# A change to a kernel

A Trainium2 kernel in raw Bass. Each change is traced through the code before it is run; then its result is given, and at the end why.

## The inputs

From the reference program:

~~~python
D_MODEL = 1024
BATCH = 1
SEQ = 256
DEPTH = 2
N_MIXERS = 2
N_ATTN_LAYERS = (DEPTH + 1) // 2
N_SSM_LAYERS = DEPTH // 2
HEAD_DIM = 64
N_HEADS = D_MODEL // (2 * HEAD_DIM)
Q_BLOCK = 128
REL_BUCKETS = 32
REL_MAX_DIST = 128
GROUP_CH = 16
GROUPS = D_MODEL // GROUP_CH
SSM_STATE = 64
SSM_CHUNK = 128
D_FF = 2816
FFN_RESIDUAL = 0.5
PLE_DIM = 256
N_NORMS = 8
RMS_EPS = 1e-6
NEG_INF = -1e30
DEPTH_2 = 1
N_Q_HEADS = 8
N_KV_HEADS = 2
WINDOW = 128
ATT_BLOCK = 128
N_BUCKETS = 32
MAX_DISTANCE = 128
REC_HEADS = 4
REC_KEY_DIM = 128
REC_VAL_DIM = 128
REC_CHUNK = 64
EPS = 1e-6
ATT_Q_W = N_Q_HEADS * HEAD_DIM
ATT_KV_W = N_KV_HEADS * HEAD_DIM
REC_K_W = REC_HEADS * REC_KEY_DIM
REC_V_W = REC_HEADS * REC_VAL_DIM
IN_W = ATT_Q_W + 2 * ATT_KV_W + 2 * REC_K_W + 2 * REC_V_W + 2 * D_MODEL
_drawn_inputs = setup_inputs
def setup_inputs(seed=0):
    out = dict(first_inputs(seed))
    for name, value in second_inputs(seed + 1).items():
        if name != "x":
            out[name + "_2"] = value
    return out
def setup_inputs(seed=0):
    import zlib
    import numpy as np
    out = dict(_drawn_inputs(seed))
    spreads = {}
    factors = {'ssm_lam_re': 64.0,
     'ssm_b_re': 2.856,
     'ssm_b_im': 2.865,
     'ssm_c_re': 2.846,
     'ssm_c_im': 2.875,
     'ssm_b_glu': 8.0,
     'rel_bias_2': 3.139,
     'norm_ffn1_2': 6.564,
     'norm_mix_2': 4.636,
     'attn_sinks_2': 64.0,
     'rec_norm_2': 34.198,
     'norm_ffn2_2': 6.859,
     'norm_ple_2': 64.0,
     'w_ple_gate_2': 2.921}
    for name, (base, spread) in spreads.items():
        noise = np.random.default_rng([zlib.crc32(name.encode()), seed]).standard_normal(out[name].shape)
        drawn = base * np.exp(spread * noise) if base else spread * noise
        out[name] = __import__('jax').numpy.asarray(drawn.astype(out[name].dtype))
    for name, factor in factors.items():
        out[name] = (out[name] * factor).astype(out[name].dtype)
    return out
~~~

## The kernel

This version passes the check below. Parts that the changes do not touch are left out, as marked.

~~~python
import math
from contextlib import ExitStack
import numpy as np
import concourse.bass as bass
from concourse import mybir
D = 1024
S = 256
FF = 2816
NF = FF // 128
U = 2048
HU = U // 2
NRAW = 4
NSPLIT = 4
AHEAD = 3
T = 2
NC = S // T
NG = 23
NROW = 2
MAGIC = 12582912.0
TWO_PI = 6.2831850051879883
class I:
    @staticmethod
    def tensor_tensor(*a, **k):
        return lambda e: e.tensor_tensor(*a, **k)
    @staticmethod
    def tensor_scalar(*a, **k):
        return lambda e: e.tensor_scalar(*a, **k)
    @staticmethod
    def scalar_tensor_tensor(*a, **k):
        return lambda e: e.scalar_tensor_tensor(*a, **k)
    @staticmethod
    def tensor_copy(*a, **k):
        return lambda e: e.tensor_copy(*a, **k)
    @staticmethod
    def tensor_reduce(*a, **k):
        return lambda e: e.tensor_reduce(*a, **k)
    @staticmethod
    def tensor_tensor_scan(*a, **k):
        return lambda e: e.tensor_tensor_scan(*a, **k)
    @staticmethod
    def reciprocal(*a, **k):
        return lambda e: e.reciprocal(*a, **k)
    @staticmethod
    def memset(*a, **k):
        return lambda e: e.memset(*a, **k)
    @staticmethod
    def activation(*a, **k):
        return lambda e: e.activation(*a, **k)
    @staticmethod
    def matmul(*a, **k):
        return lambda e: e.matmul(*a, **k)
    @staticmethod
    def transpose(*a, **k):
        return lambda e: e.transpose(*a, **k)
class Queue:
    def __init__(self, sem):
        self.sem, self.count, self.ops, self.seen = sem, 0, [], {}
    def wait(self, *toks):
        for sem, value in toks:
            if self.seen.get(id(sem), 0) < value:
                self.seen[id(sem)] = value
                self.ops.append(lambda e, s=sem, v=value: e.wait_ge(s, v))
    def do(self, op, *toks):
        self.wait(*toks)
        self.count += 1
        self.ops.append(lambda e: op(e).then_inc(self.sem, 1))
        return (self.sem, self.count)
    def link(self, op, *toks):
        return self.do(op, *toks, (self.sem, self.count))
    def quiet(self, op):
        self.ops.append(op)
    def run(self, e):
        for op in self.ops:
            op(e)
def program(nc, w, rows, cols, pT, b1c, ssm_s, ssm_b, ssm_c, oh, iot, idn, eo, x, out, scr):
    f32, f32r, i32 = mybir.dt.float32, mybir.dt.float32r, mybir.dt.int32
    ALU, ACT, AX = mybir.AluOpType, mybir.ActivationFunctionType, mybir.AxisListType
    MUL, ADD, SUB, MAX = ALU.mult, ALU.add, ALU.subtract, ALU.max
    ctx = ExitStack()
    with ctx:
        def sb(name, shape, dt=f32):
            return ctx.enter_context(nc.sbuf_tensor(name, shape, dt))
        def sem(name):
            return ctx.enter_context(nc.semaphore(name))
# ... lines 85 to 87 left out
        X = sb("X", [128, 2, D])
        xn = sb("xn", [128, 2, D])
        xhi = sb("xhi", [128, 8, S], f32r)
        xlo = sb("xlo", [128, 8, S], f32r)
        hhi = sb("hhi", [128, 4, S], f32r)
        hlo = sb("hlo", [128, 4, S], f32r)
# ... lines 94 to 96 left out
        phi = sb("phi", [128, 2, S], f32r)
        plo = sb("plo", [128, 2, S], f32r)
# ... lines 99 to 102 left out
        SW = 21248
        SC = sb("SC", [128, SW])
        PS = ctx.enter_context(nc.psum_tensor("PS", [128, 8, 512], f32))
        V, A, G, PE, SP = (Queue(sem(n)) for n in ("s_dve", "s_act", "s_pool", "s_pe", "s_sp"))
        s_raw = [sem(f"s_raw{i}") for i in range(NRAW)]
        s_g = [sem(f"s_g{i}") for i in range(NROW)]
        s_out = sem("s_out")
        small = [0]
        def load(dst, src, *toks, q=SP, **kw):
            s = sem(f"s_ld{small[0]}")
            small[0] += 1
            q.wait(*toks)
            q.quiet(lambda e: e.dma_start(dst, src, **kw).then_inc(s, 16))
            return (s, 16)
        n_units = w.shape[0]
        n_half = 2 * n_units
        lo_tok = {}
        pe_done = {}
        loaded = [0]
        split_n = [0]
        def load_unit(u):
            slot = u % NRAW
            if u >= NRAW:
                SP.wait(lo_tok[2 * (u - NRAW) + 1])
            SP.quiet(lambda e: e.dma_start(raw[:, slot, :], w[u]).then_inc(s_raw[slot], 16))
        def split(v):
            u, half, slot = v // 2, v % 2, v % NSPLIT
            src = raw[:, u % NRAW, half * HU:(half + 1) * HU]
            hi, lo = whi[:, slot, :], wlo[:, slot, :]
            there = (s_raw[u % NRAW], 16 * (u // NRAW + 1))
            free = [pe_done[v - NSPLIT]] if v >= NSPLIT else []
            t = A.do(I.activation(hi, src, ACT.Copy), there, *free)
            lo_tok[v] = V.do(I.tensor_tensor(lo, src, hi.bitcast(f32), SUB), t)
            if half and u + NRAW < n_units:
                load_unit(u + NRAW)
        def use(v):
            while split_n[0] <= min(v + AHEAD, n_half - 1):
                split(split_n[0])
                split_n[0] += 1
            PE.wait(lo_tok[v])
            return whi[:, v % NSPLIT, :], wlo[:, v % NSPLIT, :]
        vn = [0]
        def next_half():
            v = vn[0]
            vn[0] += 1
            return (v, *use(v))
        def mm(o, l, r, start, stop):
            PE.quiet(I.matmul(o, l, r, start=start, stop=stop))
        def mm_t(o, l, r, start, stop):
            return PE.do(I.matmul(o, l, r, start=start, stop=stop))
        bf = [[] for _ in range(8)]
        fillers = []
        def fill(n=1):
            for _ in range(n):
                while fillers:
                    try:
                        next(fillers[0])
                        break
                    except StopIteration:
                        fillers.pop(0)
        def drain():
            while fillers:
                fill()
        gn = [0]
        g_free = {}
        g_order = list(range(NG))
        def load_row(i):
            slot = i % NROW
            if i >= NROW:
                SP.wait(g_free[i - NROW])
            SP.quiet(lambda e: e.dma_start(gr[:, slot, :], rows[g_order[i]:g_order[i] + 1, :].to_broadcast([128, D]))
                     .then_inc(s_g[slot], 16))
        def row():
            i = gn[0]
            gn[0] += 1
            return gr[:, i % NROW, :], (s_g[i % NROW], 16 * (i // NROW + 1)), i
        def row_done(i, tok):
            g_free[i] = tok
            if i + NROW < NG:
                load_row(i + NROW)
        stc = [0]
        def stat(n=1):
            stc[0] += n
            assert stc[0] <= 640
            return st[:, stc[0] - n:stc[0]]
        t_id = load(idt[:, :], idn)
        t_x = [load(X[:, h, :], x[0, 128 * h:128 * h + 128, :]) for h in range(2)]
        t_b1 = load(b1t[:, :], b1c)
        t_ct = load(ct[:, :], cols)
        for i in range(NROW):
            load_row(i)
        for u in range(NRAW):
            load_unit(u)
        mh = stat(16)
        t_mh = G.do(I.memset(mh, -0.5))
        def rstd(ss, n, width, tok):
            ms, r = stat(n), stat(n)
            t = G.do(I.tensor_scalar(ms, ss, 1.0 / width, 1e-6, MUL, ADD), *tok)
            t = G.do(I.tensor_tensor(r, ms, mh[:, 0:n], ALU.pow), t, t_mh)
            return r, t
        xt = list(t_x)
        xn_free = [[], []]
        xT_free = []
        xT_tok = []
        def transposed(h, banks, xt_in):
            for kq in range(2):
                b = banks[kq]
                PE.wait(*bf[b], t_id, xt_in)
                for i in range(4):
                    o, a = PS[:, b, 128 * i:128 * i + 128], xn[:, h, 128 * (4 * kq + i):128 * (4 * kq + i) + 128]
                    if i < 3:
                        PE.quiet(I.transpose(o, a, idt[:, :]))
                    else:
                        t = PE.do(I.transpose(o, a, idt[:, :]))
                xn_free[h] = [t]
                p = PS[:, b, :].rearrange("p (k t) -> p k t", k=4)
                hi = xhi[:, 4 * kq:4 * kq + 4, 128 * h:128 * h + 128]
                lo = xlo[:, 4 * kq:4 * kq + 4, 128 * h:128 * h + 128]
                ta = A.do(I.activation(hi, p, ACT.Copy), t, *xT_free)
                tv = V.do(I.tensor_tensor(lo, p, hi.bitcast(f32), SUB), ta)
                bf[b] = [tv]
                xT_tok.append(tv)
        def norm_x():
            g, tg, gi = row()
            xT_tok.clear()
            for h in range(2):
                ss = stat()
                t = A.do(I.activation(xn[:, h, :], X[:, h, :], ACT.Square, accum_out=ss), xt[h], *xn_free[h])
                r, t = rstd(ss, 1, D, [t])
                t = V.do(I.scalar_tensor_tensor(xn[:, h, :], X[:, h, :], r, g, MUL, MUL), t, tg)
                transposed(h, (4 + 2 * h, 5 + 2 * h), t)
            row_done(gi, t)
        def add_normed(y_tok, half_w, y):
            g, tg, gi = row()
            for h in range(2):
                ss = stat()
                src, toks = y(h)
                t = A.do(I.activation(xn[:, h, :], src, ACT.Square, accum_out=ss),
                         *y_tok, *toks, *xn_free[h])
                r, t = rstd(ss, 1, D, [t])
                t = V.do(I.scalar_tensor_tensor(xn[:, h, :], src, r, g, MUL, MUL), t, tg)
                tx = V.do(I.scalar_tensor_tensor(X[:, h, :], xn[:, h, :], half_w, X[:, h, :], MUL, ADD), t, xt[h])
                xt[h] = tx
                xn_free[h] = [tx]
                for b in (2 * h, 2 * h + 1):
                    bf[b] = [t]
            row_done(gi, tx)
        def flat(b):
            return PS[:, b:b + 2, :].rearrange("p a n -> p (a n)")
        def ybank(h):
            return flat(2 * h), []
        def as_half(v, hi, lo, ahi, alo, first, last, base=0, n=D):
            t = None
            for h in range(2):
                l_hi, l_lo = ahi[:, 128 * h:128 * h + 128], alo[:, 128 * h:128 * h + 128]
                for i, (l, r) in enumerate(((l_hi, hi), (l_hi, lo), (l_lo, hi))):
                    for c in range(2):
                        o = PS[:, base + 2 * h + c, :]
                        args = (o, l, r[:, 512 * c:512 * c + 512], first and i == 0, last and i == 2)
                        if h == 1 and i == 2 and c == 1:
                            t = mm_t(*args)
                        else:
                            mm(*args)
            pe_done[v] = t
            return t
        def linear_as(ahi, alo, kts, base=0, toks=()):
            for b in range(base, base + 4):
                PE.wait(*bf[b])
            PE.wait(*toks)
            for k in range(kts):
                v, hi, lo = next_half()
                t = as_half(v, hi, lo, ahi[:, k, :], alo[:, k, :], k == 0, k == kts - 1, base)
                fill()
            return t
        def ws_half(o, k0=0):
            v, hi, lo = next_half()
            hi, lo = (a.rearrange("p (k n) -> p k n", k=8) for a in (hi, lo))
            for k in range(8):
                mm(o, hi[:, k, :], xhi[:, k, :], k == 0, False)
                mm(o, hi[:, k, :], xlo[:, k, :], False, False)
                if k < 7:
                    mm(o, lo[:, k, :], xhi[:, k, :], False, False)
            pe_done[v] = mm_t(o, lo[:, 7, :], xhi[:, 7, :], False, True)
            return pe_done[v]
        h_free = [[] for _ in range(4)]
        sg_free = [[], []]
        hf_free = [[], []]
        def ffn():
            h_tok = {}
            def up(f):
                b = 4 + f % 3
                PE.wait(*bf[b], *xT_tok)
                ws_half(PS[:, b, 0:S])
                t = ws_half(PS[:, b, S:2 * S])
                ts = A.do(I.activation(sg[:, f % 2, :], PS[:, b, 0:S], ACT.Silu), t, *sg_free[f % 2])
                tm = V.do(I.tensor_tensor(hf[:, f % 2, :], PS[:, b, S:2 * S], sg[:, f % 2, :], MUL),
                          ts, *hf_free[f % 2])
                bf[b] = [tm]
                sg_free[f % 2] = [tm]
                th = A.do(I.activation(hhi[:, f % 4, :], hf[:, f % 2, :], ACT.Copy), tm, *h_free[f % 4])
                tl = V.do(I.tensor_tensor(hlo[:, f % 4, :], hf[:, f % 2, :], hhi[:, f % 4, :].bitcast(f32), SUB), th)
                hf_free[f % 2] = [tl]
                h_tok[f] = tl
                fill()
            def down(j):
                for f in (2 * j, 2 * j + 1):
                    v, hi, lo = next_half()
                    if f == 0:
                        for b in range(4):
                            PE.wait(*bf[b])
                    PE.wait(h_tok[f])
                    t = as_half(v, hi, lo, hhi[:, f % 4, :], hlo[:, f % 4, :], f == 0, f == NF - 1)
                    h_free[f % 4] = [t]
                return t
            for j in range(NF // 2):
                up(2 * j)
                up(2 * j + 1)
                if j == NF // 2 - 1:
                    xT_free[:] = [pe_done[vn[0] - 1]]
                if j:
                    down(j - 1)
            return down(NF // 2 - 1)
        def ple(layer, normed):
            prj = SC[:, 0:2 * D].rearrange("p (h n) -> p h n", h=2)
            pr = SC[:, 2 * D:2 * D + 2 * S].rearrange("p (k t) -> p k t", k=2)
            tp = load(pr, pT[layer], *sc_free)
            ta = A.do(I.activation(phi[:, :, :], pr, ACT.Copy), tp, *p_free)
            tv = V.do(I.tensor_tensor(plo[:, :, :], pr, phi[:, :, :].bitcast(f32), SUB), ta)
            t = linear_as(phi, plo, 2, base=4, toks=[tv])
            p_free[:] = [t]
            tc = []
            for h in range(2):
                tc.append(A.do(I.activation(prj[:, h, :], flat(4 + 2 * h), ACT.Copy), t, *sc_free))
                bf[4 + 2 * h] = bf[5 + 2 * h] = [tc[h]]
            norm_x()
            t = linear_as(xhi, xlo, 8, toks=xT_tok)
            xT_free[:] = [t]
            m_tok = []
            for h in range(2):
                ts = A.do(I.activation(xn[:, h, :], flat(2 * h), ACT.Sigmoid), t, *xn_free[h])
                bf[2 * h] = bf[2 * h + 1] = [ts]
                m_tok.append(V.do(I.tensor_tensor(prj[:, h, :], prj[:, h, :], xn[:, h, :], MUL), ts, tc[h]))
                xn_free[h] = [m_tok[h]]
            if normed:
                add_normed([], 1.0, lambda h: (prj[:, h, :], [m_tok[h]]))
            else:
                for h in range(2):
                    xt[h] = V.do(I.tensor_tensor(X[:, h, :], X[:, h, :], prj[:, h, :], ADD), m_tok[h], xt[h])
            sc_free[:] = [xt[0], xt[1]]
        sc_free = []
        p_free = []
        class Cut:
            def __init__(self, at=0):
                self.at = at
            def __call__(self, n):
                self.at += n
                assert self.at <= SW, self.at
                return SC[:, self.at - n:self.at]
        def in128(a):
            return a.rearrange("p (b t) -> p b t", t=128)
        def turned(a):
            return in128(a)[:, :, ::-1]
        def bias_tiles(k, cut, nh, hole):
# ... lines 366 to 370 left out
            t2 = load(ohs[0:32, :], oh, *sc_free)
            PE.wait(*bf[7], t1, t2)
            t = mm_t(PS[0:nh, 7, 0:384], tab[0:32, 0:nh], ohs[0:32, :], True, True)
            t = V.do(I.tensor_copy(vec[0:nh, :], PS[0:nh, 7, 0:384]), t)
# ... lines 375 to 384 left out
        def diff_attention():
# ... lines 386 to 398 left out
            for h in range(8):
                b = 4 + h % 3
                PE.wait(*bf[b], *xT_tok)
                ws_half(PS[:, b, 0:S])
                t = ws_half(PS[:, b, S:2 * S])
                ta = A.do(I.activation(turned(q[:, h, :]), in128(PS[:, b, 0:S]), ACT.Copy, scale=0.125), t, *sc_free)
                tq[h] = A.do(I.activation(kk[:, h, :], PS[:, b, S:2 * S], ACT.Copy), t)
                bf[b] = [tq[h]]
            t = linear_as(xhi, xlo, 8, toks=xT_tok)
            xT_free[:] = [t]
            for h in range(2):
                tvv = A.do(I.activation(vv[:, h, :], flat(2 * h), ACT.Copy), t)
                bf[2 * h] = bf[2 * h + 1] = [tvv]
            pr_free = [[] for _ in range(4)]
            sc_fr = [[] for _ in range(4)]
# ... lines 414 to 418 left out
            for h in range(8):
# ... lines 420 to 446 left out
                pr_free[i0] = pr_free[i1] = [ta[-1]]
                PE.wait(*bf[6], *ta, t_id)
                for c in range(3):
                    o, a = PS[:, 6, 128 * c:128 * c + 128], at[:, h % 2, 128 * c:128 * c + 128]
# ... lines 451 to 453 left out
                bf[6] = [t]
                PE.wait(*bf[7], t, tvv)
                vc = slice(128 * h, 128 * h + 128)
                mm(PS[:, 7, 128:256], aT[:, h % 2, 0:128], vv[:, 0, vc], True, False)
# ... lines 458 to 468 left out
            for c in range(2):
                for h in range(8):
                    vc = slice(128 * h, 128 * h + 128)
                    tn = V.do(I.scalar_tensor_tensor(xn[:, c, vc], o_s[:, c, vc], r[:, 2 * h + c:2 * h + c + 1], g8, MUL, MUL),
                              t, tg8, *xn_free[c])
                transposed(c, (4 + 2 * c, 5 + 2 * c), tn)
            sc_free[:] = [tn, xT_tok[-1], t]
            t = linear_as(xhi, xlo, 8, toks=xT_tok)
            xT_free[:] = [t]
            return t
        ssm = {}
        def small_exp(dst, src, tmp, t):
            kf, r, p = tmp[0:3]
            ki = tmp[3].bitcast(i32)
            t = V.do(I.tensor_scalar(kf, src, 1.4426950408889634, MAGIC, MUL, ADD), t)
            t = V.do(I.tensor_scalar(kf, kf, MAGIC, -126.0, SUB, MAX), t)
            t = V.do(I.tensor_scalar(kf, kf, 127.0, None, ALU.min), t)
            t = V.do(I.scalar_tensor_tensor(r, kf, -0.693145751953125, src, MUL, ADD), t)
            t = V.do(I.scalar_tensor_tensor(r, kf, -1.42860682030941723212e-6, r, MUL, ADD), t)
            c = [1.0 / math.factorial(i) for i in range(9)]
            t = V.do(I.tensor_scalar(p, r, c[8], c[7], MUL, ADD), t)
            for i in range(6, -1, -1):
                t = V.do(I.tensor_tensor(p, p, r, MUL), t)
                t = V.do(I.tensor_scalar(p, p, c[i], None, ADD), t)
            t = V.do(I.tensor_scalar(kf, kf, 127.0, 8388608.0, ADD, MUL), t)
            t = V.do(I.tensor_copy(ki, kf), t)
            return V.do(I.tensor_tensor(dst, p, ki.bitcast(f32), MUL), t)
        def ssm_prep():
# ... lines 497 to 523 left out
            def turns(o, f, t):
                t = ts(o, f, MAGIC, MAGIC, ADD, SUB, t)
                return tt(o, f, o, SUB, t)
# ... lines 527 to 549 left out
            def bc(a):
                return a[:, :, None].to_broadcast([128, 32, 32])
            def cmul(our, oui, xr, xi, zr, zi, toks, last):
                a = tt(our, xr, bc(zr), MUL, *toks)
                b = tt(t1, xi, bc(zi), MUL, *toks, *last)
                a = tt(our, our, t1, SUB, a, b)
                b = tt(oui, xr, bc(zi), MUL, *toks)
                c = tt(t1, xi, bc(zr), MUL, a)
                return [a, tt(oui, oui, t1, ADD, b, c)]
# ... lines 559 to 601 left out
        def s5():
# ... lines 603 to 608 left out
            vr, vi, zr, zi, t1 = (cut(N4) for _ in range(5))
            xr, xi = ([cut(N4) for _ in range(2)] for _ in range(2))
            yy = cut(S)
            pre = ssm["toks"]
            t_io = load(io, iot, *pre)
            tt = lambda o, a, b, op, *k: V.link(I.tensor_tensor(o, a, b, op), *k)
            ts = lambda o, a, s1, s2, o1, o2, *k: V.link(I.tensor_scalar(o, a, s1, s2, o1, o2), *k)
            p4 = lambda a: a.rearrange("p (j n) -> p j n", j=4)
            t_u = []
# ... lines 618 to 638 left out
            for c in range(8):
                i = c % 2
                by = 4 + i
                PE.wait(*bf[0], *bf[1], *bf[2], *bf[3], *bf[by], *t_u, *pre)
                for j in range(4):
                    for k in range(2):
# ... lines 645 to 697 left out
            g1, tg1, gi1 = row()
            g2, tg2, gi2 = row()
            t = linear_as(xhi, xlo, 8, toks=xT_tok)
            z1 = zb[0]
            for h in range(2):
                tz1 = V.link(I.tensor_tensor(z1[:, h, :], flat(2 * h), g1, ADD), t, tg1)
                bf[2 * h] = bf[2 * h + 1] = [tz1]
            row_done(gi1, tz1)
            t = linear_as(xhi, xlo, 8, base=4, toks=xT_tok)
            xT_free[:] = [t]
            m_tok = []
            for h in range(2):
                t2 = V.link(I.tensor_tensor(xn[:, h, :], flat(4 + 2 * h), g2, ADD), t, tg2, *xn_free[h])
                bf[4 + 2 * h] = bf[5 + 2 * h] = [t2]
                t3 = A.do(I.activation(xn[:, h, :], xn[:, h, :], ACT.Sigmoid), t2)
                m_tok.append(V.link(I.tensor_tensor(z1[:, h, :], z1[:, h, :], xn[:, h, :], MUL), t3))
                xn_free[h] = [m_tok[h]]
            row_done(gi2, t2)
            add_normed([], 1.0, lambda h: (z1[:, h, :], [m_tok[h]]))
            sc_free[:] = [xt[0], xt[1]]
        yy2 = sg[:, 0, :]
        yy_free = []
        def mixers():
# ... lines 721 to 745 left out
            def pair_ws():
                b = 4 + pair_ws.n % 3
                pair_ws.n += 1
                PE.wait(*bf[b], *xT_tok)
                ws_half(PS[:, b, 0:S])
                return b, ws_half(PS[:, b, S:2 * S])
# ... lines 752 to 777 left out
            def intra():
                p_free = [[], []]
                tg = t_q
                for s in range(31, -1, -1):
                    i = s % 2
                    n = 32 - s
                    P = c5(pp[i])
# ... lines 785 to 937 left out
            free = [t6, tn, t_a, t_A, *t_s]
            t_sg = []
            for m in range(2):
                t = linear_as(xhi, xlo, 8, toks=xT_tok, base=4 * m)
                for h in range(2):
                    b = 4 * m + 2 * h
                    t_sg.append(A.do(I.activation(sgm[m][:, h, :], flat(b), ACT.Sigmoid), t, *free))
                    bf[b] = bf[b + 1] = [t_sg[-1]]
            xT_free[:] = [t]
# ... lines 947 to 956 left out
            for n in range(8):
# ... lines 958 to 1001 left out
                if n % 2:
# ... lines 1003 to 1005 left out
                    bf[bo] = [tv]
                    t_at[j] = tv
            for h in range(4):
                ta = A.do(I.activation(xhi[:, 4 + h, :], rec[:, h, :], ACT.Copy), *t_re, *xT_free)
                t_r = V.do(I.tensor_tensor(xlo[:, 4 + h, :], rec[:, h, :], xhi[:, 4 + h, :].bitcast(f32), SUB), ta)
            ya = linear_as(xhi[:, 0:4, :], xlo[:, 0:4, :], 4, toks=t_at)
            yb = linear_as(xhi[:, 4:8, :], xlo[:, 4:8, :], 4, base=4, toks=[t_r])
            xT_free[:] = [yb]
            xT_tok.clear()
            for h in range(2):
                t1 = tt(sgm[0][:, h, :], flat(2 * h), sgm[0][:, h, :], MUL, ya, *t_sg)
                t2 = tt(sgm[1][:, h, :], flat(4 + 2 * h), sgm[1][:, h, :], MUL, yb)
                bf[2 * h] = bf[2 * h + 1] = [t1]
                bf[4 + 2 * h] = bf[5 + 2 * h] = [t2]
                t = tt(xn[:, h, :], sgm[0][:, h, :], sgm[1][:, h, :], ADD, t1, t2, *xn_free[h])
                transposed(h, (4 + 2 * h, 5 + 2 * h), t)
            t = linear_as(xhi, xlo, 8, toks=xT_tok)
            xT_free[:] = [t]
            sc_free[:] = [xT_tok[-1], t1, t2]
            for h in range(2):
                xt[h] = tt(X[:, h, :], X[:, h, :], flat(2 * h), ADD, t, xt[h])
                bf[2 * h] = bf[2 * h + 1] = [xt[h]]
        b1snk = sb("snkt", [128, 8])
        lam, le = stat(4), stat(2)
        lv, lp = hf[:, 0, :], hf[:, 1, 0:128]
        tl = load(lv, ssm_s[2].to_broadcast([128, 256]))
        t1 = V.do(I.tensor_tensor(lp[:, 0:64], lv[:, 0:64], lv[:, 64:128], MUL), tl)
        t2 = V.do(I.tensor_tensor(lp[:, 64:128], lv[:, 128:192], lv[:, 192:256], MUL), tl)
        tl = V.do(I.tensor_reduce(lam[:, 0:2], lp.rearrange("p (a b) -> p a b", a=2), AX.X, ADD), t1, t2)
        hf_free[0] = hf_free[1] = [tl]
        tl = A.do(I.activation(le, lam[:, 0:2], ACT.Exp), tl)
        tl = V.do(I.tensor_tensor(lam[:, 2:3], le[:, 0:1], le[:, 1:2], SUB), tl)
        t_lamv = V.do(I.tensor_scalar(lam[:, 3:4], lam[:, 2:3], 0.2, None, ADD), tl)
        lamv = lam[:, 3:4]
        t_snk = load(b1snk[:, :], ssm_s[3].to_broadcast([128, 8]))
        for layer in range(2):
            norm_x()
            if layer == 1:
                fillers.append(ssm_prep())
            t = ffn()
            drain()
            add_normed([t], 0.5, ybank)
            norm_x()
            if layer == 0:
                t = diff_attention()
                add_normed([t], 1.0, ybank)
            else:
                s5()
            norm_x()
            t = ffn()
            add_normed([t], 0.5, ybank)
            ple(layer, True)
        def add_half(t):
            for h in range(2):
                xt[h] = V.do(I.scalar_tensor_tensor(X[:, h, :], flat(2 * h), 0.5, X[:, h, :], MUL, ADD), t, xt[h])
                bf[2 * h] = bf[2 * h + 1] = [xt[h]]
        norm_x()
        add_half(ffn())
        norm_x()
        mixers()
        norm_x()
        add_half(ffn())
        ple(2, False)
        g, tg, gi = row()
        for h in range(2):
            ss = stat()
            t = A.do(I.activation(xn[:, h, :], X[:, h, :], ACT.Square, accum_out=ss), xt[h], *xn_free[h])
            r, t = rstd(ss, 1, D, [t])
            t = V.do(I.scalar_tensor_tensor(xn[:, h, :], X[:, h, :], r, g, MUL, MUL), t, tg)
            SP.wait(t)
            SP.quiet(lambda e, h=h: e.dma_start(out[0, 128 * h:128 * h + 128, :], xn[:, h, :]).then_inc(s_out, 16))
        SP.wait((s_out, 32))
        assert vn[0] == n_half and gn[0] == NG, (vn, n_half, gn)
        block = ctx.enter_context(nc.Block())
        block.sync(SP.run)
        block.gpsimd(G.run)
        block.scalar(A.run)
        block.vector(V.run)
        block.tensor(PE.run)
def pack(i):
    units = []
    def ws(*tiles):
        units.append(np.concatenate([t.reshape(8, 128, 128).transpose(1, 0, 2).reshape(128, HU) for t in tiles], 1))
    def rows_(m, n=1024):
        per = U // n
        k = m.reshape(-1, per, 128, n)
        for j in range(k.shape[0]):
            units.append(k[j].transpose(1, 0, 2).reshape(128, U))
    def ffn(w_in, w_out):
        down = w_out.reshape(NF // 2, 256, D)
        for j in range(NF // 2):
            for f in (2 * j, 2 * j + 1):
                ws(w_in[:, 128 * f:128 * f + 128], w_in[:, FF + 128 * f:FF + 128 * f + 128])
            if j:
                rows_(down[j - 1])
        rows_(down[NF // 2 - 1])
# ... lines 1102 to 1123 left out
    head = lambda h: aq[:, 64 * h:64 * h + 64]
# ... lines 1125 to 1139 left out
def bucket_rows():
    n = np.maximum(255 - np.arange(384), 0)
    nf = np.maximum(n, 1).astype(np.float32)
    large = 16 + (np.log(nf / np.float32(16)) / np.float32(math.log(8)) * np.float32(16)).astype(np.int32)
    b = np.where(n < 16, n, np.minimum(large, 31))
    return (np.arange(32)[:, None] == b[None, :]).astype(np.float32)
# ... lines 1146 to 1169 left out
    def padded(a):
        o = np.zeros((2, 64, 32, 2, 16), np.float32)
        for k in range(2):
            o[k, :, :, k, :] = a.reshape(32, 2, 64, 16)[:, k].transpose(1, 0, 2)
        return o.reshape(128, 32, 32)
# ... lines 1175 to 1185 left out
def kernel(**inputs):
    import concourse.bacc as bacc
    from concourse.bass_utils import run_bass_kernel_spmd
    a = layout(inputs)
    nc = bacc.Bacc("TRN2", target_bir_lowering=False, num_devices=1)
    d = {k: nc.dram_tensor("in_" + k, v.shape, mybir.dt.float32, kind="ExternalInput").ap() for k, v in a.items()}
    out = nc.dram_tensor("out_0", (1, S, D), mybir.dt.float32, kind="ExternalOutput").ap()
    scr = nc.dram_tensor("scratch", (2, 16, 384), mybir.dt.float32).ap()
    program(nc, d["w"], d["rows"], d["cols"], d["pT"], d["b1c"], (d["tab"], d["par"], d["lam"], d["snk"]),
            d["sb"], d["sc"], d["oh"], d["iot"], d["idn"], d["eo"], d["x"], out, scr)
    r = run_bass_kernel_spmd(nc, [{"in_" + k: v for k, v in a.items()}], core_ids=[0])
    return r.results[0]["out_0"]
~~~

## The check

Each version is built for the chip and then run in the instruction-level simulator with its race detector on. The run must end, and the outputs must be finite and agree with the reference within bounds. A version can fail by a data race, a semaphore race, a deadlock, NaN or inf, wrong values, a read of memory that it has not written, or a refusal by the build. The simulator fills memory that was never written with NaN and refuses most reads of bytes that still belong to an earlier tile.

## Change 1, to the kernel above

~~~diff
--- before.py
+++ after.py
@@ -135,17 +135,18 @@
             lo_tok[v] = V.do(I.tensor_tensor(lo, src, hi.bitcast(f32), SUB), t)
             if half and u + NRAW < n_units:
                 load_unit(u + NRAW)
-        def use(v):
-            while split_n[0] <= min(v + AHEAD, n_half - 1):
+        def use(v, now=True):
+            while split_n[0] <= min(v + AHEAD, n_half - 1) and (split_n[0] < NSPLIT or split_n[0] - NSPLIT in pe_done):
                 split(split_n[0])
                 split_n[0] += 1
-            PE.wait(lo_tok[v])
+            if now:
+                PE.wait(lo_tok[v])
             return whi[:, v % NSPLIT, :], wlo[:, v % NSPLIT, :]
         vn = [0]
-        def next_half():
+        def next_half(now=True):
             v = vn[0]
             vn[0] += 1
-            return (v, *use(v))
+            return (v, *use(v, now))
         def mm(o, l, r, start, stop):
             PE.quiet(I.matmul(o, l, r, start=start, stop=stop))
         def mm_t(o, l, r, start, stop):
@@ -185,14 +186,17 @@
             stc[0] += n
             assert stc[0] <= 640
             return st[:, stc[0] - n:stc[0]]
+        t_x = [load(X[:, h, :], x[0, 128 * h:128 * h + 128, :]) for h in range(2)]
         t_id = load(idt[:, :], idn)
-        t_x = [load(X[:, h, :], x[0, 128 * h:128 * h + 128, :]) for h in range(2)]
+        load_row(0)
+        for u in range(2):
+            load_unit(u)
+        for i in range(1, NROW):
+            load_row(i)
+        for u in range(2, NRAW):
+            load_unit(u)
         t_b1 = load(b1t[:, :], b1c)
         t_ct = load(ct[:, :], cols)
-        for i in range(NROW):
-            load_row(i)
-        for u in range(NRAW):
-            load_unit(u)
         mh = stat(16)
         t_mh = G.do(I.memset(mh, -0.5))
         def rstd(ss, n, width, tok):
@@ -222,78 +226,137 @@
                 tv = V.do(I.tensor_tensor(lo, p, hi.bitcast(f32), SUB), ta)
                 bf[b] = [tv]
                 xT_tok.append(tv)
-        def norm_x():
-            g, tg, gi = row()
+        TRB = ((4, 5), (6, 7))
+        def settle(src=None, w=1.0, post=True, hook=None, banks=TRB, make=None):
+            if src and post:
+                g1, tg1, gi1 = row()
+            g2, tg2, gi2 = row()
             xT_tok.clear()
-            for h in range(2):
+            jt = []
+            def half(h):
+                junk = SC[:, SW - 2 * D + D * h:SW - D + D * h]
+                t = None
+                if src:
+                    y, toks, pb = src(h)
+                if src and post:
+                    ss = stat(2)
+                    lo, hi = slice(0, 512), slice(512, D)
+                    t1 = A.do(I.activation(junk[:, lo], y[:, lo], ACT.Square, scale=1 / (32 * w), accum_out=ss[:, 0:1]), *toks, *sc_free)
+                    ty = V.do(I.tensor_tensor(xn[:, h, hi], y[:, hi], g1[:, hi], MUL), *toks, tg1, *xn_free[h])
+                    t = A.do(I.activation(junk[:, hi], y[:, hi], ACT.Square, scale=1 / (32 * w), accum_out=ss[:, 1:2]), ty)
+                    ty = V.do(I.tensor_tensor(xn[:, h, lo], y[:, lo], g1[:, lo], MUL), t1)
+                    for b in pb:
+                        bf[b] = [t, ty]
+                    yield
+                    ms, r = stat(), stat()
+                    tr = G.do(I.tensor_scalar(ms, ss[:, 0:1], ss[:, 1:2], 1e-6 / (w * w), ADD, ADD), t)
+                    tr = G.do(I.tensor_tensor(r, ms, mh[:, 0:1], ALU.pow), tr, t_mh)
+                    xt[h] = V.do(I.scalar_tensor_tensor(X[:, h, :], xn[:, h, :], r, X[:, h, :], MUL, ADD), tr, ty, xt[h])
+                    if h:
+                        row_done(gi1, ty)
+                elif src:
+                    xt[h] = V.do(I.scalar_tensor_tensor(X[:, h, :], y, w, X[:, h, :], MUL, ADD), *toks, xt[h])
+                    for b in pb:
+                        bf[b] = [xt[h]]
+                    yield
+                else:
+                    yield
                 ss = stat()
-                t = A.do(I.activation(xn[:, h, :], X[:, h, :], ACT.Square, accum_out=ss), xt[h], *xn_free[h])
-                r, t = rstd(ss, 1, D, [t])
-                t = V.do(I.scalar_tensor_tensor(xn[:, h, :], X[:, h, :], r, g, MUL, MUL), t, tg)
-                transposed(h, (4 + 2 * h, 5 + 2 * h), t)
-            row_done(gi, t)
-        def add_normed(y_tok, half_w, y):
-            g, tg, gi = row()
-            for h in range(2):
-                ss = stat()
-                src, toks = y(h)
-                t = A.do(I.activation(xn[:, h, :], src, ACT.Square, accum_out=ss),
-                         *y_tok, *toks, *xn_free[h])
-                r, t = rstd(ss, 1, D, [t])
-                t = V.do(I.scalar_tensor_tensor(xn[:, h, :], src, r, g, MUL, MUL), t, tg)
-                tx = V.do(I.scalar_tensor_tensor(X[:, h, :], xn[:, h, :], half_w, X[:, h, :], MUL, ADD), t, xt[h])
-                xt[h] = tx
-                xn_free[h] = [tx]
-                for b in (2 * h, 2 * h + 1):
-                    bf[b] = [t]
-            row_done(gi, tx)
+                t = A.do(I.activation(junk, X[:, h, :], ACT.Square, accum_out=ss), xt[h], *sc_free, *([t] if t else []))
+                jt.append(t)
+                r, tr = rstd(ss, 1, D, [t])
+                yield
+                t = V.do(I.scalar_tensor_tensor(xn[:, h, :], X[:, h, :], r, g2, MUL, MUL), tr, tg2, *xn_free[h])
+                if h:
+                    row_done(gi2, t)
+                yield
+                (make or transposed)(h, banks[h], t)
+            halves = [half(0), half(1)]
+            for i, h in enumerate((0, 0, 1, 0, 1, 0, 1, 1)):
+                next(halves[h], None)
+                if i == 4 and hook:
+                    hook()
+            sc_free.extend(jt)
         def flat(b):
             return PS[:, b:b + 2, :].rearrange("p a n -> p (a n)")
-        def ybank(h):
-            return flat(2 * h), []
-        def as_half(v, hi, lo, ahi, alo, first, last, base=0, n=D):
-            t = None
+        def ybank(toks):
+            return lambda h: (flat(2 * h), [toks[h]], (2 * h, 2 * h + 1))
+        def as_run(parts, base=0, by=((), ())):
+            toks = []
             for h in range(2):
-                l_hi, l_lo = ahi[:, 128 * h:128 * h + 128], alo[:, 128 * h:128 * h + 128]
-                for i, (l, r) in enumerate(((l_hi, hi), (l_hi, lo), (l_lo, hi))):
-                    for c in range(2):
-                        o = PS[:, base + 2 * h + c, :]
-                        args = (o, l, r[:, 512 * c:512 * c + 512], first and i == 0, last and i == 2)
-                        if h == 1 and i == 2 and c == 1:
-                            t = mm_t(*args)
-                        else:
-                            mm(*args)
-            pe_done[v] = t
-            return t
-        def linear_as(ahi, alo, kts, base=0, toks=()):
+                PE.wait(*by[h])
+                for v, hi, lo, ahi, alo, first, last in parts:
+                    PE.wait(lo_tok[v])
+                    l_hi, l_lo = ahi[:, 128 * h:128 * h + 128], alo[:, 128 * h:128 * h + 128]
+                    for i, (l, r) in enumerate(((l_hi, hi), (l_hi, lo), (l_lo, hi))):
+                        for c in range(2):
+                            o = PS[:, base + 2 * h + c, :]
+                            args = (o, l, r[:, 512 * c:512 * c + 512], first and i == 0, last and i == 2)
+                            if i == 2 and c == 1:
+                                t = mm_t(*args)
+                            else:
+                                mm(*args)
+                    if h:
+                        pe_done[v] = t
+                toks.append(t)
+            return toks
+        def linear_as(ahi, alo, kts, base=0, toks=(), head=1, tail=1, by_half=False):
             for b in range(base, base + 4):
                 PE.wait(*bf[b])
-            PE.wait(*toks)
-            for k in range(kts):
-                v, hi, lo = next_half()
-                t = as_half(v, hi, lo, ahi[:, k, :], alo[:, k, :], k == 0, k == kts - 1, base)
+            groups = [list(range(head))] + [[k] for k in range(head, kts - tail)] + [list(range(kts - tail, kts))]
+            for ks in filter(None, groups):
+                parts = []
+                for k in ks:
+                    v, hi, lo = next_half(len(ks) == 1)
+                    parts.append((v, hi, lo, ahi[:, k, :], alo[:, k, :], k == 0, k == kts - 1))
+                if by_half and len(ks) > 1:
+                    t = as_run(parts, base, (toks[:2], toks[2:]))
+                else:
+                    PE.wait(*toks)
+                    t = as_run(parts, base)
                 fill()
             return t
-        def ws_half(o, k0=0):
-            v, hi, lo = next_half()
+        def ws_mm(o, hi, lo, c=slice(0, S)):
             hi, lo = (a.rearrange("p (k n) -> p k n", k=8) for a in (hi, lo))
             for k in range(8):
-                mm(o, hi[:, k, :], xhi[:, k, :], k == 0, False)
-                mm(o, hi[:, k, :], xlo[:, k, :], False, False)
+                mm(o, hi[:, k, :], xhi[:, k, c], k == 0, False)
+                mm(o, hi[:, k, :], xlo[:, k, c], False, False)
                 if k < 7:
-                    mm(o, lo[:, k, :], xhi[:, k, :], False, False)
-            pe_done[v] = mm_t(o, lo[:, 7, :], xhi[:, 7, :], False, True)
+                    mm(o, lo[:, k, :], xhi[:, k, c], False, False)
+            return mm_t(o, lo[:, 7, :], xhi[:, 7, c], False, True)
+        def ws_half(o):
+            v, hi, lo = next_half()
+            pe_done[v] = ws_mm(o, hi, lo)
             return pe_done[v]
+        def ws_first(banks):
+            parts = []
+            for b in banks:
+                for n in range(2):
+                    parts.append((b, n, *next_half(False)))
+            t = {}
+            for h in range(2):
+                PE.wait(*xT_tok[2 * h:2 * h + 2])
+                for b, n, v, hi, lo in parts:
+                    PE.wait(lo_tok[v], *bf[b])
+                    a = S * n + 128 * h
+                    t[b] = ws_mm(PS[:, b, a:a + 128], hi, lo, slice(128 * h, 128 * h + 128))
+                    if h:
+                        pe_done[v] = t[b]
+            return t
         h_free = [[] for _ in range(4)]
         sg_free = [[], []]
         hf_free = [[], []]
         def ffn():
             h_tok = {}
+            first = ws_first((4, 5))
             def up(f):
                 b = 4 + f % 3
-                PE.wait(*bf[b], *xT_tok)
-                ws_half(PS[:, b, 0:S])
-                t = ws_half(PS[:, b, S:2 * S])
+                if f < 2:
+                    t = first[b]
+                else:
+                    PE.wait(*bf[b], *xT_tok)
+                    ws_half(PS[:, b, 0:S])
+                    t = ws_half(PS[:, b, S:2 * S])
                 ts = A.do(I.activation(sg[:, f % 2, :], PS[:, b, 0:S], ACT.Silu), t, *sg_free[f % 2])
                 tm = V.do(I.tensor_tensor(hf[:, f % 2, :], PS[:, b, S:2 * S], sg[:, f % 2, :], MUL),
                           ts, *hf_free[f % 2])
@@ -305,15 +368,22 @@
                 h_tok[f] = tl
                 fill()
             def down(j):
+                last = j == NF // 2 - 1
+                parts = []
                 for f in (2 * j, 2 * j + 1):
-                    v, hi, lo = next_half()
+                    v, hi, lo = next_half(not last)
                     if f == 0:
                         for b in range(4):
                             PE.wait(*bf[b])
                     PE.wait(h_tok[f])
-                    t = as_half(v, hi, lo, hhi[:, f % 4, :], hlo[:, f % 4, :], f == 0, f == NF - 1)
-                    h_free[f % 4] = [t]
-                return t
+                    parts.append((v, hi, lo, hhi[:, f % 4, :], hlo[:, f % 4, :], f == 0, f == NF - 1))
+                    if not last:
+                        h_free[f % 4] = [as_run(parts)[1]]
+                        parts = []
+                if last:
+                    t = as_run(parts)
+                    h_free[2 * j % 4] = h_free[(2 * j + 1) % 4] = [t[1]]
+                    return t
             for j in range(NF // 2):
                 up(2 * j)
                 up(2 * j + 1)
@@ -322,33 +392,32 @@
                 if j:
                     down(j - 1)
             return down(NF // 2 - 1)
-        def ple(layer, normed):
-            prj = SC[:, 0:2 * D].rearrange("p (h n) -> p h n", h=2)
+        def ple_start(layer):
             pr = SC[:, 2 * D:2 * D + 2 * S].rearrange("p (k t) -> p k t", k=2)
             tp = load(pr, pT[layer], *sc_free)
             ta = A.do(I.activation(phi[:, :, :], pr, ACT.Copy), tp, *p_free)
-            tv = V.do(I.tensor_tensor(plo[:, :, :], pr, phi[:, :, :].bitcast(f32), SUB), ta)
-            t = linear_as(phi, plo, 2, base=4, toks=[tv])
-            p_free[:] = [t]
+            t_p[:] = [V.do(I.tensor_tensor(plo[:, :, :], pr, phi[:, :, :].bitcast(f32), SUB), ta)]
+        t_p = []
+        def ple(y, w, post, normed, last=None):
+            prj = SC[:, 0:2 * D].rearrange("p (h n) -> p h n", h=2)
+            tpj = linear_as(phi, plo, 2, base=4, toks=t_p, head=2, tail=0)
+            p_free[:] = [tpj[1]]
             tc = []
-            for h in range(2):
-                tc.append(A.do(I.activation(prj[:, h, :], flat(4 + 2 * h), ACT.Copy), t, *sc_free))
-                bf[4 + 2 * h] = bf[5 + 2 * h] = [tc[h]]
-            norm_x()
-            t = linear_as(xhi, xlo, 8, toks=xT_tok)
-            xT_free[:] = [t]
+            def keep():
+                for h in range(2):
+                    tc.append(A.do(I.activation(prj[:, h, :], flat(4 + 2 * h), ACT.Copy), tpj[h], *sc_free))
+                    bf[4 + 2 * h] = bf[5 + 2 * h] = [tc[h]]
+            settle(y, w, post, hook=keep, banks=((0, 1), (2, 3)))
+            t = linear_as(xhi, xlo, 8, base=4, toks=xT_tok, head=4, tail=2, by_half=True)
+            xT_free[:] = [t[1]]
             m_tok = []
             for h in range(2):
-                ts = A.do(I.activation(xn[:, h, :], flat(2 * h), ACT.Sigmoid), t, *xn_free[h])
-                bf[2 * h] = bf[2 * h + 1] = [ts]
+                ts = A.do(I.activation(xn[:, h, :], flat(4 + 2 * h), ACT.Sigmoid), t[h], *xn_free[h])
+                bf[4 + 2 * h] = bf[5 + 2 * h] = [ts]
                 m_tok.append(V.do(I.tensor_tensor(prj[:, h, :], prj[:, h, :], xn[:, h, :], MUL), ts, tc[h]))
                 xn_free[h] = [m_tok[h]]
-            if normed:
-                add_normed([], 1.0, lambda h: (prj[:, h, :], [m_tok[h]]))
-            else:
-                for h in range(2):
-                    xt[h] = V.do(I.tensor_tensor(X[:, h, :], X[:, h, :], prj[:, h, :], ADD), m_tok[h], xt[h])
-            sc_free[:] = [xt[0], xt[1]]
+            settle(lambda h: (prj[:, h, :], [m_tok[h]], ()), 1.0, normed, make=last)
+            sc_free.extend([xt[0], xt[1]])
         sc_free = []
         p_free = []
         class Cut:
@@ -405,9 +474,9 @@
                 tq[h] = A.do(I.activation(kk[:, h, :], PS[:, b, S:2 * S], ACT.Copy), t)
                 bf[b] = [tq[h]]
             t = linear_as(xhi, xlo, 8, toks=xT_tok)
-            xT_free[:] = [t]
+            xT_free[:] = [t[1]]
             for h in range(2):
-                tvv = A.do(I.activation(vv[:, h, :], flat(2 * h), ACT.Copy), t)
+                tvv = A.do(I.activation(vv[:, h, :], flat(2 * h), ACT.Copy), t[h])
                 bf[2 * h] = bf[2 * h + 1] = [tvv]
             pr_free = [[] for _ in range(4)]
             sc_fr = [[] for _ in range(4)]
@@ -473,8 +542,8 @@
                               t, tg8, *xn_free[c])
                 transposed(c, (4 + 2 * c, 5 + 2 * c), tn)
             sc_free[:] = [tn, xT_tok[-1], t]
-            t = linear_as(xhi, xlo, 8, toks=xT_tok)
-            xT_free[:] = [t]
+            t = linear_as(xhi, xlo, 8, toks=xT_tok, head=4, tail=2, by_half=True)
+            xT_free[:] = [t[1]]
             return t
         ssm = {}
         def small_exp(dst, src, tmp, t):
@@ -609,7 +678,7 @@
             vr, vi, zr, zi, t1 = (cut(N4) for _ in range(5))
             xr, xi = ([cut(N4) for _ in range(2)] for _ in range(2))
             yy = cut(S)
-            pre = ssm["toks"]
+            pre = ssm["toks"] + sc_free
             t_io = load(io, iot, *pre)
             tt = lambda o, a, b, op, *k: V.link(I.tensor_tensor(o, a, b, op), *k)
             ts = lambda o, a, s1, s2, o1, o2, *k: V.link(I.tensor_scalar(o, a, s1, s2, o1, o2), *k)
@@ -700,21 +769,22 @@
             t = linear_as(xhi, xlo, 8, toks=xT_tok)
             z1 = zb[0]
             for h in range(2):
-                tz1 = V.link(I.tensor_tensor(z1[:, h, :], flat(2 * h), g1, ADD), t, tg1)
+                tz1 = V.link(I.tensor_tensor(z1[:, h, :], flat(2 * h), g1, ADD), t[h], tg1)
                 bf[2 * h] = bf[2 * h + 1] = [tz1]
             row_done(gi1, tz1)
-            t = linear_as(xhi, xlo, 8, base=4, toks=xT_tok)
-            xT_free[:] = [t]
+            t = linear_as(xhi, xlo, 8, base=4, toks=xT_tok, tail=2)
+            xT_free[:] = [t[1]]
             m_tok = []
             for h in range(2):
-                t2 = V.link(I.tensor_tensor(xn[:, h, :], flat(4 + 2 * h), g2, ADD), t, tg2, *xn_free[h])
+                t2 = V.link(I.tensor_tensor(xn[:, h, :], flat(4 + 2 * h), g2, ADD), t[h], tg2, *xn_free[h])
                 bf[4 + 2 * h] = bf[5 + 2 * h] = [t2]
                 t3 = A.do(I.activation(xn[:, h, :], xn[:, h, :], ACT.Sigmoid), t2)
                 m_tok.append(V.link(I.tensor_tensor(z1[:, h, :], z1[:, h, :], xn[:, h, :], MUL), t3))
                 xn_free[h] = [m_tok[h]]
             row_done(gi2, t2)
-            add_normed([], 1.0, lambda h: (z1[:, h, :], [m_tok[h]]))
-            sc_free[:] = [xt[0], xt[1]]
+            sc_free[:] = []
+            settle(lambda h: (z1[:, h, :], [m_tok[h]], ()))
+            sc_free.extend([xt[0], xt[1]])
         yy2 = sg[:, 0, :]
         yy_free = []
         def mixers():
@@ -938,7 +1008,7 @@
             free = [t6, tn, t_a, t_A, *t_s]
             t_sg = []
             for m in range(2):
-                t = linear_as(xhi, xlo, 8, toks=xT_tok, base=4 * m)
+                t = linear_as(xhi, xlo, 8, toks=xT_tok, base=4 * m)[1]
                 for h in range(2):
                     b = 4 * m + 2 * h
                     t_sg.append(A.do(I.activation(sgm[m][:, h, :], flat(b), ACT.Sigmoid), t, *free))
@@ -1008,8 +1078,8 @@
             for h in range(4):
                 ta = A.do(I.activation(xhi[:, 4 + h, :], rec[:, h, :], ACT.Copy), *t_re, *xT_free)
                 t_r = V.do(I.tensor_tensor(xlo[:, 4 + h, :], rec[:, h, :], xhi[:, 4 + h, :].bitcast(f32), SUB), ta)
-            ya = linear_as(xhi[:, 0:4, :], xlo[:, 0:4, :], 4, toks=t_at)
-            yb = linear_as(xhi[:, 4:8, :], xlo[:, 4:8, :], 4, base=4, toks=[t_r])
+            ya = linear_as(xhi[:, 0:4, :], xlo[:, 0:4, :], 4, toks=t_at)[1]
+            yb = linear_as(xhi[:, 4:8, :], xlo[:, 4:8, :], 4, base=4, toks=[t_r])[1]
             xT_free[:] = [yb]
             xT_tok.clear()
             for h in range(2):
@@ -1019,13 +1089,12 @@
                 bf[4 + 2 * h] = bf[5 + 2 * h] = [t2]
                 t = tt(xn[:, h, :], sgm[0][:, h, :], sgm[1][:, h, :], ADD, t1, t2, *xn_free[h])
                 transposed(h, (4 + 2 * h, 5 + 2 * h), t)
-            t = linear_as(xhi, xlo, 8, toks=xT_tok)
-            xT_free[:] = [t]
+            t = linear_as(xhi, xlo, 8, toks=xT_tok, head=4, tail=2, by_half=True)
+            xT_free[:] = [t[1]]
             sc_free[:] = [xT_tok[-1], t1, t2]
-            for h in range(2):
-                xt[h] = tt(X[:, h, :], X[:, h, :], flat(2 * h), ADD, t, xt[h])
-                bf[2 * h] = bf[2 * h + 1] = [xt[h]]
+            return t
         b1snk = sb("snkt", [128, 8])
+        settle()
         lam, le = stat(4), stat(2)
         lv, lp = hf[:, 0, :], hf[:, 1, 0:128]
         tl = load(lv, ssm_s[2].to_broadcast([128, 256]))
@@ -1039,41 +1108,29 @@
         lamv = lam[:, 3:4]
         t_snk = load(b1snk[:, :], ssm_s[3].to_broadcast([128, 8]))
         for layer in range(2):
-            norm_x()
             if layer == 1:
                 fillers.append(ssm_prep())
             t = ffn()
             drain()
-            add_normed([t], 0.5, ybank)
-            norm_x()
+            settle(ybank(t), 0.5)
             if layer == 0:
                 t = diff_attention()
-                add_normed([t], 1.0, ybank)
+                settle(ybank(t))
             else:
                 s5()
-            norm_x()
+            ple_start(layer)
             t = ffn()
-            add_normed([t], 0.5, ybank)
-            ple(layer, True)
-        def add_half(t):
-            for h in range(2):
-                xt[h] = V.do(I.scalar_tensor_tensor(X[:, h, :], flat(2 * h), 0.5, X[:, h, :], MUL, ADD), t, xt[h])
-                bf[2 * h] = bf[2 * h + 1] = [xt[h]]
-        norm_x()
-        add_half(ffn())
-        norm_x()
-        mixers()
-        norm_x()
-        add_half(ffn())
-        ple(2, False)
-        g, tg, gi = row()
-        for h in range(2):
-            ss = stat()
-            t = A.do(I.activation(xn[:, h, :], X[:, h, :], ACT.Square, accum_out=ss), xt[h], *xn_free[h])
-            r, t = rstd(ss, 1, D, [t])
-            t = V.do(I.scalar_tensor_tensor(xn[:, h, :], X[:, h, :], r, g, MUL, MUL), t, tg)
+            ple(ybank(t), 0.5, True, True)
+        t = ffn()
+        settle(ybank(t), 0.5, False)
+        t = mixers()
+        settle(ybank(t), 1.0, False)
+        ple_start(2)
+        t = ffn()
+        def store(h, banks, t):
             SP.wait(t)
-            SP.quiet(lambda e, h=h: e.dma_start(out[0, 128 * h:128 * h + 128, :], xn[:, h, :]).then_inc(s_out, 16))
+            SP.quiet(lambda e: e.dma_start(out[0, 128 * h:128 * h + 128, :], xn[:, h, :]).then_inc(s_out, 16))
+        ple(ybank(t), 0.5, False, False, last=store)
         SP.wait((s_out, 32))
         assert vn[0] == n_half and gn[0] == NG, (vn, n_half, gn)
         block = ctx.enter_context(nc.Block())
~~~

### Trace

1. Diff in order.
- `use`/`next_half` gain `now`, and `split` is gated on `pe_done`.
- The start-up loads are reordered on SP (s_raw, s_g).
- `norm_x`/`add_normed` become the interleaved `settle`: xn, X, st, PSUM 0-7, junk `SC[19200:21248]`.
- `as_half` becomes `as_run`, with one token per half; `linear_as` gains `head`, `tail`, `by_half` and returns a list.
- `ws_first` handles the first four halves of each ffn (banks 4, 5). The last `down` is grouped.
- `ple` is split into `ple_start` and `ple`, with banks 0-3 and 4-7 exchanged.
- Callers index `t[h]` or `[1]`; s5's `pre` gains `sc_free`; `mixers` returns `t`; the final norm goes through `store`.

2. Weight splitting with NSPLIT = 4, AHEAD = 3. First `ws_first`: v=0 splits 0..3. At v=1 the next split is 4, which needs `pe_done[0]`; that is absent, so the loop stops. v=2 and v=3 add nothing, and `lo_tok[0..3]` all exist when `PE.wait(lo_tok[v], *bf[b])` is emitted. After h=1, `pe_done[0..3]` exist, so use(4) splits 4..7. Middle case, `head=4, tail=2` from v0: the head needs v0..v0+3, all split at v0. use(v0+4) splits to v0+7. use(v0+6) reaches v0+9 at most, needing `pe_done[v0+5]`, present. use(v0+7) stops at v0+10. Last trip: n_half-1 is v0+7, already split. No missing key.

3. Can the grouping deadlock? Every token passed to `wait` comes from an operation emitted earlier, so emission order is a topological order over the queues. The exceptions are DMA counts written before the load: s_raw and s_g. `load_unit(u+4)` is emitted at split(2u+1), before split(2u+8). For rows, `settle` takes gi1 and gi2 = gi1+1 at once with NROW = 2; the two earlier rows have had `row_done` in preceding code, so both loads are already on SP. In s5 the two bias rows are also released before `settle`. Each slot has one load in flight, since `load_row` waits `g_free`, so 16*(i//2+1) cannot be met early. No cycle, no ambiguous count.

4. Row order: first norm, then post-norm/pre-norm pairs, with s5's two rows between. The old calls took them in the same sequence, and a non-post `settle` takes only g2. The total stays at 23.

5. `settle` schedule (0,0,1,0,1,0,1,1): each half gets four `next` calls, and the generator has three yields plus its end. Both `elif src` and `else` yield once as well. `transposed(0)` precedes `transposed(1)`, so `xT_tok` holds two entries for h=0 and then two for h=1, after the clear. That matches `xT_tok[2*h:2*h+2]`.

6. Do ACT and DVE meet in a PSUM bank? For h=0, ACT squares bank 0 while DVE multiplies bank 1. ACT's second half waits `ty` (DVE on bank 1), and DVE's second waits `t1` (ACT on bank 0). The Trainium skill's PSUM page says two engines in one bank and quadrant collide, even on reads; these waits exclude it. PE may meanwhile be in banks 2-3 for h=1. `bf[b] = [t, ty]` holds later PE writes for both readers.

7. Arithmetic: scale 1/(32w) squared and summed gives mean(y²)/w². The addition is 1e-6/w², and pow -0.5 gives w·rsqrt(mean+eps). xn = y·g1, then X += xn·r. For w=0.5 this is the old result. Pool's operands ss, ms, r and mh are all in SBUF, with one pointer scalar and one immediate. Both `ss` columns are written before `t` fires.

8. PSUM groups in `ws_first`: bank 4 gets columns 0:128 and 256:384 for h=0, then 128:256 and 384:512. Each group runs start to stop before the next starts. The PSUM page says the first matmul clears bits, not data, over the bank, so completed sums survive. In `as_run` each 512-column group owns its bank, and the parts keep k order.

9. Token per half: `toks[0]` follows the last h=0 matmul, and matmuls complete in program order. `pe_done[v]` is set only at h=1, after both halves have read whi/wlo. Good for slot reuse.

10. `ple`: projection groups are [0,1], empty, empty; the filter removes the empties. It writes banks 4-7 after `bf[4..7]`. `keep` at i=4 copies them, setting `bf` to `tc`; transposes use banks 0-3, whose `bf` is set by `settle`. The gate linear with base=4 waits `tc`. pr sits at SC 2048:2560, prj at 0:2048, junk from 19200: disjoint. phi is rewritten only after `p_free = [tpj[1]]`.

11. Junk lifetime. Junk waits `*sc_free`, and `sc_free.extend(jt)` makes later users wait. Compute users also follow `xT_tok`, which follows rstd, which follows the square; loads such as `ohs` wait `sc_free`. In s5 `sc_free` is emptied, but junk waits `m_tok[h]`, late in the linked DVE chain and behind the final PE reads. s5's new loads wait `ssm["toks"] + sc_free`.

12. Open place: layer 1's first `settle` writes junk after `ssm_prep`, whose buffers also lie in SC, and the ACT write waits no `ssm["toks"]`. Does prep reach 19200? Its cuts are left out. s5's printed lines take nine N4 cuts and `yy`, which suggests scratch rather than prep data at the top, but the printed lines do not settle it.

13. Does `diff_attention` clear `xT_tok` before its two `transposed` calls? `toks[:2]` needs that, and the lines are left out. In `mixers`, `xT_tok.clear()` is printed. With `st`, each post settle adds one column per half, 16 in all against the 640 bound; the full total is hidden.

14. xn and X: `xn_free` is waited before the first DVE write; the low half follows on the same queue after that wait. The X update waits `tr, ty, xt[h]`, and the next square waits the new `xt[h]`. `store` sends xn after the final DVE write, giving s_out 2·16 = 32.

15. Forecast: no printed line yields a fault. The riskiest new access is the junk write into shared SC; `*sc_free` with `sc_free.extend(jt)` closes it except against unseen prep buffers. A data race there or in attention's `by_half` wait is the main alternative; a pass is expected.

Verdict before the run: it passes the check (chance of passing: 73 in 100).

### Result

The version passed the check.

## Why change 1 passed

A near version failed with a data race:

~~~text
PsumBankConflict: PSUM bank conflict (core 0): DVE READ(PS) and the earlier Activation READ(PS) both use PSUM bank 0, partitions 0-31, and nothing orders them: the earlier instruction is Activation instruction #120 and engine DVE is only synchronized with Activation instructions through #119.
Prior Instruction I-1134 : ACT Activation wait:S[s_act]>=2 out=[dt.float32@SC_set+19200:[[21248, 128], [1, 1024]], dt.float32@st_set+28:[[640, 128], [1, 1]]] in=[dt.float32@PS_set:[[4096, 128], [1, 1024]], 0, 1, 0] func=ActivationFunctionType.Square  update:S[s_act]++1
[cut]
~~~

From that version to this one:

~~~diff
--- before.py
+++ after.py
@@ -200,7 +200,7 @@
         mh = stat(16)
         t_mh = G.do(I.memset(mh, -0.5))
-        def rstd(ss, n, width, tok, w=1.0):
+        def rstd(ss, n, width, tok):
             ms, r = stat(n), stat(n)
-            t = G.do(I.tensor_scalar(ms, ss, 1.0 / (width * w * w), 1e-6 / (w * w), MUL, ADD), *tok)
+            t = G.do(I.tensor_scalar(ms, ss, 1.0 / width, 1e-6, MUL, ADD), *tok)
             t = G.do(I.tensor_tensor(r, ms, mh[:, 0:n], ALU.pow), t, t_mh)
             return r, t
@@ -240,11 +240,16 @@
                     y, toks, pb = src(h)
                 if src and post:
-                    ss = stat()
-                    t = A.do(I.activation(junk, y, ACT.Square, accum_out=ss), *toks, *sc_free)
-                    ty = V.do(I.tensor_tensor(xn[:, h, :], y, g1, MUL), *toks, tg1, *xn_free[h])
+                    ss = stat(2)
+                    lo, hi = slice(0, 512), slice(512, D)
+                    t1 = A.do(I.activation(junk[:, lo], y[:, lo], ACT.Square, scale=1 / (32 * w), accum_out=ss[:, 0:1]), *toks, *sc_free)
+                    ty = V.do(I.tensor_tensor(xn[:, h, hi], y[:, hi], g1[:, hi], MUL), *toks, tg1, *xn_free[h])
+                    t = A.do(I.activation(junk[:, hi], y[:, hi], ACT.Square, scale=1 / (32 * w), accum_out=ss[:, 1:2]), ty)
+                    ty = V.do(I.tensor_tensor(xn[:, h, lo], y[:, lo], g1[:, lo], MUL), t1)
                     for b in pb:
                         bf[b] = [t, ty]
                     yield
-                    r, tr = rstd(ss, 1, D, [t], w)
+                    ms, r = stat(), stat()
+                    tr = G.do(I.tensor_scalar(ms, ss[:, 0:1], ss[:, 1:2], 1e-6 / (w * w), ADD, ADD), t)
+                    tr = G.do(I.tensor_tensor(r, ms, mh[:, 0:1], ALU.pow), tr, t_mh)
                     xt[h] = V.do(I.scalar_tensor_tensor(X[:, h, :], xn[:, h, :], r, X[:, h, :], MUL, ADD), tr, ty, xt[h])
                     if h:
~~~

The riskiest spot is the post-norm branch of `settle`, where Activation and DVE both read the same PSUM rows with no chain between their first reads. In the earlier `add_normed` the DVE multiply waited `t` from `rstd`, so it came after the Square.

The near version let `I.activation(junk, y, ACT.Square, accum_out=ss)` and `I.tensor_tensor(xn[:, h, :], y, g1, MUL)` wait for the matmuls and for their buffers (`sc_free`; `tg1` and `xn_free[h]`), but neither for the other. Its run reported a bank 0 conflict with Activation #120, a Square over `[1, 1024]` of PS writing `SC_set+19200`. The DVE instruction's own line is cut; it is likely that multiply.

This version splits the row at 512 fp32 columns, exactly one 2 KiB bank. Activation takes `lo` while DVE takes `hi`. They then exchange: the second Square waits `ty`, and the second multiply waits `t1`. Each crossing is therefore ordered, and `bf[b] = [t, ty]` holds later matmuls back behind both last readers.

The rule is the Trainium skill's PSUM page, and the message agrees: two engines in one bank and 32-partition quadrant collide, reads against reads included. `scale=1 / (32 * w)` makes the two partial sums add to mean(y²)/w², so the norm keeps its value.

On a chip. No chip run of this version is shown, and a pass in the simulator leaves that open.

The trace in hindsight. The forecast was right. Step 6 decided it, testing the bank exchange through `ty` and `t1`, the very lines the near version lacked. One harmless slip: step 10 says "Projection groups are [0,1], empty, empty". With head=2, tail=0 and kts=2 the middle comprehension adds no group, so there is [0,1] and one empty list. Steps 12 and 13 rested on left-out lines; the pass shows that prep buffers, `xT_tok` and the 640 bound gave no reported fault in the simulator.

To carry over. When a chain is loosened so that ScalarE and VectorE read one PSUM result concurrently, check each bank for a wait between the two engines, since read against read also collides.
